# A change to a kernel

A Trainium2 kernel in Tile for eight cores. Each change is traced through the code before it is run; then its result is given, and at the end why.

## The inputs

From the reference program:

~~~python
D_MODEL = 1024
BATCH = 1
SEQ = 2048
DEPTH = 1
MIX_WIDTH = D_MODEL
HG_HEADS = 4
HG_DK = 128
HG_DV = 128
HG_KEY_WIDTH = HG_HEADS * HG_DK
HG_VAL_WIDTH = HG_HEADS * HG_DV
HG_CHUNK = 64
ATT_HEADS = 8
ATT_KV_HEADS = 2
ATT_GROUP = ATT_HEADS // ATT_KV_HEADS
ATT_HD = 64
ATT_Q_WIDTH = ATT_HEADS * ATT_HD
ATT_KV_WIDTH = ATT_KV_HEADS * ATT_HD
WINDOW = 128
ATT_BLOCK = 128
HG_COLS = 2 * HG_KEY_WIDTH + 2 * HG_VAL_WIDTH
ATT_COLS = ATT_Q_WIDTH + 2 * ATT_KV_WIDTH
IN_COLS = HG_COLS + ATT_COLS
D_FF = 2816
CONV_W = 3
EPS = 1e-6
kernel_name = "hymba_hgrn2_swa_sink_convffn"
_drawn_inputs = setup_float32
def setup_float32(seed: int = 0) -> dict:
    key = jax.random.key(0)
    ks = jax.random.split(key, 16)
    f32 = jnp.float32
    nrm = lambda k, shape, s: jax.random.normal(k, shape, f32) * s
    return {
        "x": jax.random.normal(ks[0], (BATCH, SEQ, D_MODEL), f32),
        "norm_mix_w": 1.0 + nrm(ks[1], (DEPTH, D_MODEL), 0.02),
        "w_in": nrm(ks[2], (DEPTH, D_MODEL, IN_COLS), D_MODEL ** -0.5),
        "b_attn": nrm(ks[3], (DEPTH, ATT_COLS), 0.02),
        "lb_logits": nrm(ks[4], (DEPTH + 1, HG_KEY_WIDTH), 0.1),
        "hg_norm_w": 1.0 + nrm(ks[5], (DEPTH, HG_DV), 0.02),
        "sinks": nrm(ks[6], (DEPTH, ATT_HEADS), 0.5),
        "w_out": nrm(ks[7], (DEPTH, MIX_WIDTH, D_MODEL), MIX_WIDTH ** -0.5),
        "norm_ffn_w": 1.0 + nrm(ks[8], (DEPTH, D_MODEL), 0.02),
        "w_gate": nrm(ks[9], (DEPTH, D_MODEL, D_FF), D_MODEL ** -0.5),
        "w_up": nrm(ks[10], (DEPTH, D_MODEL, D_FF), D_MODEL ** -0.5),
        "conv_w": nrm(ks[11], (DEPTH, CONV_W, D_FF), CONV_W ** -0.5),
        "conv_b": nrm(ks[12], (DEPTH, D_FF), 0.02),
        "w_down": nrm(ks[13], (DEPTH, D_FF, D_MODEL), D_FF ** -0.5),
        "final_norm_w": 1.0 + nrm(ks[14], (D_MODEL,), 0.02),
    }
def setup_float32(seed=0):
    import zlib
    import numpy as np
    out = dict(_drawn_inputs(seed))
    spreads = {}
    factors = {'norm_mix_w': 2.805,
     'b_attn': 12.252,
     'hg_norm_w': 5.616,
     'sinks': 64.0,
     'norm_ffn_w': 4.266,
     'conv_b': 5.941,
     'final_norm_w': 23.56}
    for name, (base, spread) in spreads.items():
        noise = np.random.default_rng([zlib.crc32(name.encode()), seed]).standard_normal(out[name].shape)
        drawn = base * np.exp(spread * noise) if base else spread * noise
        out[name] = __import__('jax').numpy.asarray(drawn.astype(out[name].dtype))
    for name, factor in factors.items():
        out[name] = (out[name] * factor).astype(out[name].dtype)
    return out
def setup_inputs():
    return {k: jnp.asarray(v).astype(jnp.bfloat16) for k, v in setup_float32(0).items()}
~~~

## The kernel

This version passes the check below.

~~~python
import numpy as np
import concourse.bass as bass
import concourse.tile as tile
from concourse import mybir
from concourse.masks import make_identity
F32 = mybir.dt.float32
BF = mybir.dt.bfloat16
U16 = mybir.dt.uint16
AF = mybir.ActivationFunctionType
OP = mybir.AluOpType
AX = mybir.AxisListType
P = 128
D = 1024
KO = 8
FF = 2816
NFT = 22
EPS = 1e-6
NEG = -1e30
GROUPS = [list(range(8))]
def input_shard_spec():
    return {}
def kernel(tc, ins, outs):
    nc = tc.nc
    from contextlib import ExitStack
    with ExitStack() as es:
        es.enter_context(tc.manual_schedule())
        build(tc, nc, ins, outs, es)
def build(tc, nc, ins, outs, es):
    from contextlib import ExitStack
    out = outs[0]
    x2 = ins["x"][0]
    pid = nc.partition_id()
    V, S, G, T = nc.vector, nc.scalar, nc.gpsimd, nc.tensor
    const = es.enter_context(tc.sbuf_pool(name="const", bufs=1))
    wpool = es.enter_context(tc.sbuf_pool(name="wpool", bufs=1))
    keep = es.enter_context(tc.sbuf_pool(name="keep", bufs=1))
    small = es.enter_context(tc.sbuf_pool(name="small", bufs=1))
    mm = es.enter_context(tc.psum_pool(name="mm", bufs=4))
    tr = es.enter_context(tc.psum_pool(name="tr", bufs=2))
    acc = es.enter_context(tc.psum_pool(name="acc", bufs=1))
    mixes = ExitStack()
    act = mixes.enter_context(tc.sbuf_pool(name="act", bufs=1))
    rot = mixes.enter_context(tc.sbuf_pool(name="rot", bufs=2))
    def mmt(name):
        return mm.tile([P, 512], F32, name=name, tag="mm")
    def trt(name):
        return tr.tile([P, 1024], BF, name=name, tag="tr")
    w_in = ins["w_in"][0].rearrange("(ko p) n -> p ko n", p=P)
    w_out = ins["w_out"][0].rearrange("(k p) n -> p k n", p=P)
    w_gate = ins["w_gate"][0].rearrange("(ko p) n -> p ko n", p=P)
    w_up = ins["w_up"][0].rearrange("(ko p) n -> p ko n", p=P)
    w_down = ins["w_down"][0].rearrange("(kt p) n -> p kt n", p=P)
    paced = []
    def wdma(dst, src, eng=None, depth=2):
        d = (eng or nc.sync).dma_start(dst, src)
        if len(paced) >= depth:
            tc.add_manual_dep(d.ins, paced[-depth].name,
                              mybir.DependencyInfo(mybir.DependencyClass.Sync, mybir.DependencyReason.DATA),
                              reason="pace")
        paced.append(d.ins)
    def wtile(name, tag, k=KO, n=512):
        return wpool.tile([P, k, n], BF, name=name, tag=tag)
    S.preload_act_table_set("natural_log_exp_and_others")
    R_NM, R_BA, R_LB = 0, 8, 14
    parA = const.tile([32, P], BF, name="parA")
    ba = ins["b_attn"][0]
    S.dma_start(parA[R_NM:R_NM + 8, :], ins["norm_mix_w"][0].rearrange("(r p) -> r p", p=P))
    S.dma_start(parA[R_LB:R_LB + 8, :], ins["lb_logits"][:, :].rearrange("l (r p) -> (l r) p", p=P))
    S.dma_start(parA[R_BA:R_BA + 4, :].rearrange("j (c d) -> j c d", c=2), ba[0:512].rearrange("(c j d) -> j c d", c=2, j=4))
    S.dma_start(parA[R_BA + 4:R_BA + 6, :], ba[512:768].rearrange("(r p) -> r p", p=P))
    xt0 = keep.tile([P, D], BF, name="xt0")
    xt1 = keep.tile([P, D], BF, name="xt1")
    xth = rot.tile([P, D], BF, name="xth", tag="pts")
    nc.sync.dma_start(xt0[:], x2[bass.ds(pid * 256, P), :])
    nc.sync.dma_start(xt1[:], x2[bass.ds(pid * 256 + 128, P), :])
    xtiles = [xth, xt0, xt1]
    w_f = wtile("w_f", "s0")
    nc.sync.dma_start(w_f[:, 0:4, :], w_in[:, 0:4, 512:1024])
    nc.sync.dma_start(w_f[:, 4:8, :], w_in[:, 4:8, 512:1024])
    prev = nc.snap((pid + 7) % 8)
    nc.sync.dma_start(xth[:], x2[bass.ds(prev * 256 + 128, P), :])
    ident = const.tile([P, P], BF, name="ident")
    make_identity(nc, ident[:])
    zrow = const.tile([P, 512], BF, name="zrow")
    V.memset(zrow[:], 0.0)
    ones1 = const.tile([1, P], BF, name="ones1")
    V.memset(ones1[:], 1.0)
    epsb = const.tile([P, 1], F32, name="epsb")
    V.memset(epsb[:], EPS)
    tab = np.zeros((8, 16), np.float32)
    for c in range(8):
        tab[c, :8] = (np.arange(8) < c).astype(np.float32)
        tab[c, 8] = 1.0 if c > 0 else 0.0
        tab[c, 9] = 0.0 if c > 0 else NEG
    tabd = nc.inline_tensor(tab, name="coretab")
    ct = const.tile([P, 16], F32, name="ct")
    G.dma_start(ct[:], tabd[bass.ds(pid, 1), :].broadcast_to([P, 16]))
    bv = const.tile([1, P], BF, name="bv")
    G.dma_start(bv[:], ba[640:768].unsqueeze(0))
    sink = const.tile([P, 8], BF, name="sink")
    G.dma_start(sink[:], ins["sinks"][:, :].broadcast_to([P, 8]))
    R_NF, R_CW, R_CB, R_HN = 0, 8, 74, 96
    parB = const.tile([P, P], BF, name="parB")
    G.dma_start(parB[R_NF:R_NF + 8, :], ins["norm_ffn_w"][0].rearrange("(r p) -> r p", p=P))
    G.dma_start(parB[R_CW:R_CW + 66, :], ins["conv_w"][0].rearrange("c (r p) -> (c r) p", p=P))
    G.dma_start(parB[R_CB:R_CB + 22, :], ins["conv_b"][0].rearrange("(r p) -> r p", p=P))
    G.dma_start(parB[R_HN:R_HN + 1, :], ins["hg_norm_w"][:, :])
    seg = const.tile([P, 2, 256], BF, name="seg")
    V.memset(seg[:], 1.0)
    V.memset(seg[:, :, 0:1], 0.0)
    cmask = const.tile([P, 512], BF, name="cmask")
    V.memset(cmask[:], 1.0)
    mb = const.tile([P, 256], BF, name="mb")
    V.memset(mb[:], 0.0)
    G.affine_select(out=mb[:, 0:P], in_=mb[:, 0:P], pattern=[[1, P]], compare_op=OP.is_ge,
                    fill=NEG, base=-1, channel_multiplier=-1)
    G.affine_select(out=mb[:, P:256], in_=mb[:, P:256], pattern=[[-1, P]], compare_op=OP.is_ge,
                    fill=NEG, base=0, channel_multiplier=1)
    G.affine_select(out=cmask[:], in_=cmask[:], pattern=[[0, 4], [1, P]], compare_op=OP.is_ge,
                    fill=0.0, base=0, channel_multiplier=-1)
    scs = []
    for t in range(2):
        sc = act.tile([P, 512], BF, name=f"sc{t}")
        G.memset(sc[:], 0.0)
        scs.append(sc)
    allst = act.tile([P, 8, 520], U16, name="allst")
    va = act.tile([P, 3, 2, 65], BF, name="va")
    V.memset(va[:, :, :, 64:65], 1.0)
    colls = ExitStack()
    cc1 = colls.enter_context(tc.collective(replica_groups=GROUPS, shared_outs=[allst[:]], sems=1))
    w_kv = wtile("w_kv", "h", KO, 256)
    wdma(w_kv[:], w_in[:, :, 2560:2816])
    w_aq = wpool.tile([P, KO, 4, 2, 64], BF, name="w_aq", tag="s3")
    for j in range(4):
        for c in range(2):
            c0 = 2048 + (c * 4 + j) * 64
            wdma(w_aq[:, :, j, c, :], w_in[:, :, c0:c0 + 64], depth=8)
    w_i = wtile("w_i", "s1")
    wdma(w_i[:], w_in[:, :, 1024:1536])
    w_q = wtile("w_q", "s2")
    wdma(w_q[:], w_in[:, :, 0:512])
    w_g = wtile("w_g", "s4")
    wdma(w_g[:], w_in[:, :, 1536:2048])
    wo = [wtile("wo0", "s5", 4, D), wtile("wo1", "s6", 4, D)]
    wdma(wo[1][:], w_out[:, 4:8, :])
    wdma(wo[0][:], w_out[:, 0:4, :])
    wu, wg_ = [], []
    def fchunk(lst, src, name, c, tag):
        n = min(512, FF - c * 512)
        t_ = wtile(f"{name}{c}", tag, KO, n)
        lst.append(t_)
        wdma(t_[:], src[:, :, c * 512:c * 512 + n])
    fchunk(wu, w_up, "u", 0, "s7")
    fchunk(wg_, w_gate, "g", 0, "s8")
    fchunk(wu, w_up, "u", 1, "s9")
    wm = mmt("warm")
    for _ in range(14):
        T.matmul(wm[:], lhsT=zrow[:, 0:P], rhs=zrow[:], start=True, stop=True)
    def rsqrt(dst, ssum, n, tag):
        ln = small.tile([P, dst.shape[1]], F32, name=f"ln_{tag}")
        S.activation(ln[:], ssum, AF.Ln, scale=1.0 / n, bias=epsb[:])
        S.activation(dst, ln[:], AF.Exp, scale=-0.5)
    uT = act.tile([P, KO, 384], BF, name="uT")
    pA_ps = trt("pA_ps")
    T.transpose(pA_ps[:, 0:22], parA[0:22, :], ident[0:22, 0:22])
    pA = const.tile([P, 32], F32, name="pA")
    ssx = {}
    for i in (1, 2, 0):
        ssx[i] = small.tile([P, 1], F32, name=f"ssx{i}")
    invx = {}
    def xstat(i):
        junk = rot.tile([P, D], BF, name="junk", tag="e" if i == 2 else "junkTrue", bufs=None if i == 2 else 1)
        if i == 2:
            V.tensor_tensor_reduce(junk[:], xtiles[i][:], xtiles[i][:], 1.0, 0.0, OP.mult, OP.add, ssx[i][:])
        else:
            S.activation(junk[:], xtiles[i][:], AF.Square, accum_out=ssx[i][:])
        invx[i] = small.tile([P, 1], F32, name=f"invx{i}")
        rsqrt(invx[i][:], ssx[i][:], D, f"x{i}")
    tps = {}
    def xtrans(i):
        xn = rot.tile([P, D], BF, name="xn", tag="xn")
        V.tensor_scalar(xn[:], xtiles[i][:], invx[i][:], None, OP.mult)
        tp = trt("xtp")
        for k in range(KO):
            T.transpose(tp[:, k * P:(k + 1) * P], xn[:, k * P:(k + 1) * P], ident[:])
        tps[i] = tp
    def xevac(i):
        V.tensor_tensor(uT[:, :, i * P:(i + 1) * P], tps[i][:].rearrange("p (k t) -> p k t", k=KO),
                        pA[:, R_NM:R_NM + 8].unsqueeze(2).broadcast_to([P, KO, P]), OP.mult)
    V.tensor_copy(pA[:, 0:22], pA_ps[:, 0:22])
    xstat(1)
    xtrans(1)
    xstat(2)
    xevac(1)
    xtrans(2)
    xevac(2)
    xstat(0)
    S.preload_act_table_set("exp_and_others")
    lbd = small.tile([P, 4], F32, name="lbd")
    V.tensor_tensor(lbd[:], pA[:, R_LB:R_LB + 4], pA[:, R_LB + 4:R_LB + 8], OP.subtract)
    bk8 = small.tile([P, 1], F32, name="bk8")
    V.tensor_scalar(bk8[:], pA[:, R_BA + 4:R_BA + 5], 0.125, None, OP.mult)
    lbt = small.tile([P, 4], F32, name="lbt")
    S.activation(lbt[:], lbd[:], AF.Tanh, scale=0.5)
    cs = small.tile([P, 4], F32, name="cs")
    ncs = small.tile([P, 4], F32, name="ncs")
    omc = small.tile([P, 4], F32, name="omc")
    V.tensor_scalar(cs[:], lbt[:], -0.25, 0.25, OP.mult, OP.add)
    V.tensor_scalar(cs[:], cs[:], 0.5 - 1.4e-5, None, OP.min)
    V.tensor_scalar(ncs[:], cs[:], -1.0, None, OP.mult)
    V.tensor_scalar(omc[:], cs[:], -1.0, 1.0, OP.mult, OP.add)
    uo = slice(128, 384)
    def projT(dst, wt, c0):
        for k in range(KO):
            T.matmul(dst, lhsT=wt[:, k, c0:c0 + P], rhs=uT[:, k, uo], start=(k == 0), stop=(k == KO - 1))
    def projN(ps, wt, c0, n, tok, stop=True):
        for k in range(KO):
            T.matmul(ps, lhsT=uT[:, k, tok], rhs=wt[:, k, c0:c0 + n], start=(k == 0), stop=(stop and k == KO - 1))
    def flat(t_):
        return t_.rearrange("p h t -> p (h t)")
    th = act.tile([P, 4, 256], F32, name="th")
    lf = act.tile([P, 4, 256], F32, name="lf")
    kk = act.tile([P, 4, 256], BF, name="kk")
    bc = act.tile([P, 4, 256], F32, name="bc")
    bcf = flat(bc[:])
    vh = act.tile([P, 2, 512], BF, name="vh")
    qh = act.tile([P, 4, 256], BF, name="qh")
    kT = act.tile([P, 384], BF, name="kT")
    qT = act.tile([P, 4, 256], BF, name="qT")
    gs = act.tile([P, 2, 512], BF, name="gs")
    mixT = act.tile([P, KO, 256], BF, name="mixT")
    kend = act.tile([P, 4, 256], BF, name="kend")
    pay = act.tile([P, 520], U16, name="pay")
    Q16 = act.tile([P, 4, 256], BF, name="Q16")
    K16 = act.tile([P, 4, 256], BF, name="K16")
    K32 = act.tile([P, 4, 256], BF, name="K32")
    qe = act.tile([P, 4, 256], BF, name="qe")
    def f_proj(g):
        ps = mmt("f_ps")
        for hh in range(2):
            projT(ps[:, hh * 256:hh * 256 + 256], w_f, (g * 2 + hh) * P)
        S.activation(th[:, g * 2:g * 2 + 2, :], ps[:].rearrange("p (h t) -> p h t", h=2), AF.Tanh, scale=0.5)
    def decay(h):
        G.tensor_scalar(kk[:, h, :], th[:, h, :], ncs[:, h:h + 1], cs[:, h:h + 1], OP.mult, OP.add)
        S.activation(lf[:, h, :], th[:, h, :], AF.Ln, scale=cs[:, h:h + 1], bias=omc[:, h:h + 1])
    def scan(g):
        V.tensor_tensor_scan(flat(bc[:, g * 2:g * 2 + 2, :]), flat(seg[:]), flat(lf[:, g * 2:g * 2 + 2, :]), 0.0,
                             OP.mult, OP.add)
    def v_proj(t):
        ps = mmt("v_ps")
        projN(ps[:], w_i, 0, 512, slice((t + 1) * P, (t + 2) * P))
        S.copy(vh[:, t, :], ps[:])
    def q_proj(g):
        ps = mmt("q_ps")
        for hh in range(2):
            projT(ps[:, hh * 256:hh * 256 + 256], w_q, (g * 2 + hh) * P)
        V.tensor_scalar(qh[:, g * 2:g * 2 + 2, :], ps[:].rearrange("p (h t) -> p h t", h=2), 128.0 ** -0.5, None, OP.mult)
    def g_proj(t):
        ps = mmt("g_ps")
        projN(ps[:], w_g, 0, 512, slice((t + 1) * P, (t + 2) * P))
        gt = rot.tile([P, 512], BF, name="gt", tag="gt")
        S.activation(gt[:], ps[:], AF.Tanh, scale=0.5)
        V.scalar_tensor_tensor(gs[:, t, :], gt[:], 1.0, ps[:], OP.add, OP.mult)
    def k_proj():
        ps = mmt("k_ps")
        for k in range(KO):
            T.matmul(ps[:, 0:384], lhsT=w_kv[:, k, 0:P], rhs=uT[:, k, :], start=(k == 0), stop=(k == KO - 1))
        V.tensor_scalar(kT[:], ps[:, 0:384], 0.125, bk8[:], OP.mult, OP.add)
    def va_proj():
        ps = mmt("va_ps")
        for i in range(3):
            projN(ps[:, i * P:(i + 1) * P], w_kv, P, P, slice(i * P, (i + 1) * P), stop=False)
            T.matmul(ps[:, i * P:(i + 1) * P], lhsT=ones1[:], rhs=bv[:], start=False, stop=True)
        V.tensor_copy(va[:, :, :, 0:64], ps[:, 0:384].rearrange("p (i c d) -> p i c d", i=3, c=2))
    def aq_proj(g):
        ps = mmt("aq_ps")
        for hh in range(2):
            for k in range(KO):
                T.matmul(ps[:, hh * 256:hh * 256 + 256], lhsT=w_aq[:, k, g * 2 + hh].rearrange("p c d -> p (c d)"),
                         rhs=uT[:, k, uo], start=(k == 0), stop=(k == KO - 1))
        for hh in range(2):
            j = g * 2 + hh
            if hh == 0:
                S.activation(qT[:, j, :], ps[:, hh * 256:hh * 256 + 256], AF.Identity, bias=pA[:, R_BA + j:R_BA + j + 1])
            else:
                V.tensor_scalar(qT[:, j, :], ps[:, hh * 256:hh * 256 + 256], pA[:, R_BA + j:R_BA + j + 1], None, OP.add)
    def kend_exp(g):
        ek = rot.tile([P, 2, 256], BF, name="ek", tag="gt")
        for hh in range(2):
            h = g * 2 + hh
            S.activation(ek[:, hh, :], bc[:, h, :], AF.Exp, scale=-1.0, bias=bc[:, h, 255:256])
        V.tensor_tensor(kend[:, g * 2:g * 2 + 2, :], ek[:], kk[:, g * 2:g * 2 + 2, :], OP.mult)
    kendT = act.tile([P, 1024], BF, name="kendT")
    def kend_T():
        ktp = trt("ktp")
        for h in range(4):
            for t in range(2):
                T.transpose(ktp[:, (h * 2 + t) * P:(h * 2 + t + 1) * P], kend[:, h, t * P:(t + 1) * P], ident[:])
        S.copy(kendT[:, 0:512], ktp[:, 0:512])
        V.tensor_copy(kendT[:, 512:1024], ktp[:, 512:1024])
    def state():
        st_ps = mmt("st_ps")
        for h in range(4):
            for t in range(2):
                T.matmul(st_ps[:, h * P:(h + 1) * P], lhsT=kendT[:, (h * 2 + t) * P:(h * 2 + t + 1) * P],
                         rhs=vh[:, t, h * P:(h + 1) * P], start=(t == 0), stop=(t == 1))
        S.copy(pay[:, 0:512].bitcast(BF), st_ps[:])
    def blk(ap, B):
        return ap.rearrange("p (n b) -> p n b", b=B)
    def ldiff(B):
        bv_ = blk(bcf, B)
        d = rot.tile([P, 1024], F32, name="d", tag="d")
        G.tensor_tensor(blk(d[:], B), bv_, bv_[:, :, B // 2 - 1:B // 2].broadcast_to([P, 1024 // B, B]), OP.subtract)
        return d
    def lexp(d, B):
        e = rot.tile([P, 1024], BF, name="e", tag="e")
        ev, dv, hB = blk(e[:], B), blk(d[:], B), B // 2
        S.activation(ev[:, :, 0:hB], dv[:, :, 0:hB], AF.Exp, scale=-1.0)
        S.activation(ev[:, :, hB:B], dv[:, :, hB:B], AF.Exp)
        return e
    def lmul(e, B, name):
        m = act.tile([P, 4, 256], BF, name=name)
        mv, ev, hB = blk(flat(m[:]), B), blk(e[:], B), B // 2
        V.tensor_tensor(mv[:, :, 0:hB], ev[:, :, 0:hB], blk(flat(kk[:]), B)[:, :, 0:hB], OP.mult)
        V.tensor_tensor(mv[:, :, hB:B], ev[:, :, hB:B], blk(flat(qh[:]), B)[:, :, hB:B], OP.mult)
        return m
    K32v = blk(flat(K32[:]), 32)
    def d16_():
        b16 = blk(bcf, 16)
        d16 = rot.tile([P, 1024], F32, name="d16", tag="d")
        G.tensor_tensor(blk(d16[:], 16), b16, b16[:, :, 7:8].broadcast_to([P, 64, 16]), OP.subtract)
        return d16
    def d32_():
        b32 = blk(bcf, 32)
        dB = rot.tile([P, 32, 16], F32, name="dB", tag="d")
        G.tensor_tensor(dB[:], b32[:, :, 0:16], b32[:, :, 23:24].broadcast_to([P, 32, 16]), OP.subtract)
        return dB
    def leaf_q(d16):
        e = rot.tile([P, 1024], BF, name="eq", tag="e")
        S.activation(e[:], d16[:], AF.Exp)
        V.tensor_tensor(flat(Q16[:]), e[:], flat(qh[:]), OP.mult)
    def leaf_k(d16):
        e = rot.tile([P, 1024], BF, name="ek16", tag="e")
        S.activation(e[:], d16[:], AF.Exp, scale=-1.0)
        V.tensor_tensor(flat(K16[:]), e[:], flat(kk[:]), OP.mult)
    def leaf_32(dB):
        e = rot.tile([P, 32, 16], BF, name="eB", tag="e")
        S.activation(e[:], dB[:], AF.Exp, scale=-1.0)
        V.tensor_tensor(K32v[:, :, 0:16], e[:], blk(flat(kk[:]), 32)[:, :, 0:16], OP.mult)
        V.tensor_copy(K32v[:, :, 16:32], blk(flat(K16[:]), 32)[:, :, 16:32])
    def from_start():
        e = rot.tile([P, 1024], BF, name="eqe", tag="e")
        S.activation(e[:], bcf, AF.Exp)
        V.tensor_tensor(flat(qe[:]), e[:], flat(qh[:]), OP.mult)
    sinkv = sink[:].rearrange("p (c j) -> p c j", c=2)
    ons = [act.tile([P, 8, 64], BF, name=f"on{t}") for t in range(2)]
    att = {}
    mb0 = const.tile([P, 256], BF, name="mb0")
    def a_scores(t, g):
        mbt = mb0 if t == 0 else mb
        mx = small.tile([P, 2, 2], F32, name=f"mx{t}{g}")
        pss = []
        for c in range(2):
            r = slice(c * 64, c * 64 + 64)
            ps = mmt("s_ps")
            T.matmul(ps[:], lhsT=ident[:], rhs=mbt[:].unsqueeze(1).broadcast_to([P, 2, 256]), start=True,
                     stop=False, skip_group_check=True)
            for jj in range(2):
                T.matmul(ps[:, jj * 256:jj * 256 + 256], lhsT=qT[r, g * 2 + jj, t * P:(t + 1) * P],
                         rhs=kT[r, t * P:t * P + 256], start=False, stop=True, skip_group_check=True)
            V.tensor_reduce(mx[:, c, :], ps[:].rearrange("p (h k) -> p h k", h=2), AX.X, OP.max)
            pss.append(ps)
        sk = sinkv[:, :, g * 2:g * 2 + 2]
        nm = small.tile([P, 2, 2], F32, name=f"nm{t}{g}")
        V.tensor_tensor(nm[:], mx[:], sk, OP.max)
        V.tensor_scalar(nm[:], nm[:], -1.0, None, OP.mult)
        es_ = small.tile([P, 2, 2], F32, name=f"es{t}{g}")
        V.tensor_tensor(es_[:], nm[:], sk, OP.add)
        pe_ = rot.tile([P, 2, 2, 256], BF, name="pe", tag="pe")
        for c in range(2):
            for jj in range(2):
                S.activation(pe_[:, c, jj, :], pss[c][:, jj * 256:jj * 256 + 256], AF.Exp, bias=nm[:, c, jj:jj + 1])
        S.activation(es_[:], es_[:], AF.Exp)
        att[t, g] = (pe_, es_)
    def a_out(t, g):
        pe_, es_ = att[t, g]
        ptp = trt("ptp")
        for c in range(2):
            for jj in range(2):
                for kb in range(2):
                    i = (c * 2 + jj) * 2 + kb
                    T.transpose(ptp[:, i * P:(i + 1) * P], pe_[:, c, jj, kb * P:(kb + 1) * P], ident[:])
        pts = rot.tile([P, 1024], BF, name="pts", tag="pts")
        S.copy(pts[:, 0:512], ptp[:, 0:512])
        V.tensor_copy(pts[:, 512:1024], ptp[:, 512:1024])
        att[t, g] = (pts, es_)
    def a_pv(t, g):
        pts, es_ = att[t, g]
        po = acc.tile([P, 2, 2, 65], F32, name="po", tag=f"o_ps{g}")
        for c in range(2):
            for jj in range(2):
                for kb in range(2):
                    i = (c * 2 + jj) * 2 + kb
                    T.matmul(po[:, c, jj, :], lhsT=pts[:, i * P:(i + 1) * P], rhs=va[:, t + kb, c, :], start=(kb == 0),
                             stop=(kb == 1), skip_group_check=True)
        sm = small.tile([P, 2, 2, 1], F32, name=f"sm{t}{g}")
        V.tensor_tensor(sm[:], po[:, :, :, 64:65], es_[:].unsqueeze(3), OP.add)
        V.reciprocal(sm[:], sm[:])
        V.tensor_tensor(ons[t][:].rearrange("p (c j) d -> p c j d", c=2)[:, :, g * 2:g * 2 + 2, :], po[:, :, :, 0:64],
                        sm[:].broadcast_to([P, 2, 2, 64]), OP.mult)
    def a_fin(t):
        tp = trt("otp")
        onf = ons[t][:].rearrange("p h d -> p (h d)")
        for k in range(4):
            T.transpose(tp[:, k * P:(k + 1) * P], onf[:, k * P:(k + 1) * P], ident[:])
        S.copy(mixT[:, 4:8, t * P:(t + 1) * P], tp[:, 0:512].rearrange("p (j t) -> p j t", j=4))
    def h_scores(t):
        ps = mmt("sc_ps")
        T.matmul(ps[:], lhsT=zrow[:, 0:P], rhs=zrow[:], start=True, stop=False, skip_group_check=True)
        for h in range(4):
            o = h * P
            tb = t * P
            T.matmul(ps[0:64, o + 64:o + P], lhsT=m128[:, h, tb:tb + 64], rhs=m128[:, h, tb + 64:tb + P],
                     start=False, stop=False, skip_group_check=True)
            for j in range(2):
                s0 = 64 * j
                T.matmul(ps[s0:s0 + 32, o + s0 + 32:o + s0 + 64], lhsT=m64[:, h, tb + s0:tb + s0 + 32],
                         rhs=m64[:, h, tb + s0 + 32:tb + s0 + 64], start=False, stop=False, skip_group_check=True)
            for j in range(4):
                s0 = 32 * j
                T.matmul(ps[s0:s0 + 16, o + s0:o + s0 + 16], lhsT=K16[:, h, tb + s0:tb + s0 + 16],
                         rhs=Q16[:, h, tb + s0:tb + s0 + 16], start=False, stop=False, skip_group_check=True,
                         tile_position=(0, s0))
                T.matmul(ps[s0:s0 + 32, o + s0 + 16:o + s0 + 32], lhsT=K32[:, h, tb + s0:tb + s0 + 32],
                         rhs=Q16[:, h, tb + s0 + 16:tb + s0 + 32], start=False, stop=(h == 3 and j == 3),
                         skip_group_check=True)
        V.copy_predicated(scs[t][:], cmask[:].bitcast(U16), ps[:])
    scx = act.tile([P, 512], BF, name="scx")
    def x_scores():
        x_ps = mmt("x_ps")
        for h in range(4):
            T.matmul(x_ps[:, h * P:(h + 1) * P], lhsT=m256[:, h, 0:P], rhs=m256[:, h, P:256], start=True, stop=True)
        S.copy(scx[:], x_ps[:])
    W = small.tile([P, 7, 4], F32, name="W")
    dgs = {}
    def weights():
        Lall = small.tile([P, 8, 4], F32, name="Lall")
        V.tensor_tensor(Lall[:], allst[:, :, 512:520].bitcast(F32), ct[:, 0:8].unsqueeze(2).broadcast_to([P, 8, 4]), OP.mult)
        suf = small.tile([P, 7, 4], F32, name="suf")
        V.tensor_copy(suf[:, 6, :], Lall[:, 7, :])
        for j in range(5, -1, -1):
            V.tensor_tensor(suf[:, j, :], suf[:, j + 1, :], Lall[:, j + 1, :], OP.add)
        S.activation(W[:], suf[:], AF.Exp)
        V.tensor_tensor(W[:], W[:], ct[:, 0:7].unsqueeze(2).broadcast_to([P, 7, 4]), OP.mult)
    def diags(h, eng, js, tag):
        t_ = rot.tile([P, len(js), P], BF, name="dg" + tag, tag="dg" + tag)
        for i, j in enumerate(js):
            eng.tensor_scalar(t_[:, i, :], ident[:], W[:, j, h:h + 1], None, OP.mult)
            dgs[h, j] = t_[:, i, :]
    Sin = act.tile([P, 512], BF, name="Sin")
    o_ps = []
    def state_in(si_ps, h):
        for j in range(7):
            T.matmul(si_ps[:, h * P:(h + 1) * P], lhsT=dgs[h, j], rhs=allst[:, j, h * P:(h + 1) * P].bitcast(BF),
                     start=(j == 0), stop=(j == 6))
    def intra(t):
        ps = acc.tile([P, 512], F32, name=f"o_ps{t}", tag=f"o_ps{t}")
        for h in range(4):
            T.matmul(ps[:, h * P:(h + 1) * P], lhsT=scs[t][:, h * P:(h + 1) * P], rhs=vh[:, t, h * P:(h + 1) * P],
                     start=(h == 0), stop=False, skip_group_check=True)
        if t == 1:
            for h in range(4):
                T.matmul(ps[:, h * P:(h + 1) * P], lhsT=scx[:, h * P:(h + 1) * P], rhs=vh[:, 0, h * P:(h + 1) * P],
                         start=False, stop=False, skip_group_check=True)
        o_ps.append(ps)
    def inter(t):
        for h in range(4):
            T.matmul(o_ps[t][:, h * P:(h + 1) * P], lhsT=qe[:, h, t * P:(t + 1) * P], rhs=Sin[:, h * P:(h + 1) * P],
                     start=False, stop=(h == 3), skip_group_check=True)
    def o_norm(t):
        sso = small.tile([P, 4], F32, name=f"sso{t}")
        for h in range(4):
            junk = rot.tile([P, D], BF, name="junk", tag="junkTrue", bufs=1)
            S.activation(junk[:, 0:P], o_ps[t][:, h * P:(h + 1) * P], AF.Square, accum_out=sso[:, h:h + 1])
        invo = small.tile([P, 4], F32, name=f"invo{t}")
        rsqrt(invo[:], sso[:], 128, f"o{t}")
        og = rot.tile([P, 512], BF, name="og", tag="gt")
        for h in range(4):
            V.scalar_tensor_tensor(og[:, h * P:(h + 1) * P], o_ps[t][:, h * P:(h + 1) * P], invo[:, h:h + 1],
                                   gs[:, t, h * P:(h + 1) * P], OP.mult, OP.mult)
        return og
    def o_T(t, og):
        otp = trt("otp")
        for h in range(4):
            T.transpose(otp[:, h * P:(h + 1) * P], og[:, h * P:(h + 1) * P], ident[:])
        V.tensor_scalar(mixT[:, 0:4, t * P:(t + 1) * P], otp[:, 0:512].rearrange("p (h t) -> p h t", h=4),
                        hnw[:], None, OP.mult)
    h_ps = {}
    def outproj(t, n, ks, first, last):
        if first:
            h_ps[t, n] = mmt("h_ps")
        for k in ks:
            T.matmul(h_ps[t, n][:], lhsT=mixT[:, k, t * P:(t + 1) * P], rhs=wo[k // 4][:, k % 4, n * 512:n * 512 + 512],
                     start=(first and k == ks[0]), stop=(last and k == ks[-1]))
    f_proj(0)
    f_proj(1)
    S.preload_act_table_set("natural_log_exp_and_others")
    xtrans(0)
    xevac(0)
    for h in range(4):
        decay(h)
    k_proj()
    va_proj()
    scan(0)
    scan(1)
    aq_proj(0)
    kend_exp(0)
    kend_exp(1)
    V.tensor_copy(pay[:, 512:520].bitcast(F32), bc[:, :, 255])
    d128 = ldiff(128)
    d64 = ldiff(64)
    V.tensor_copy(mb0[:, P:256], mb[:, P:256])
    V.tensor_scalar(mb0[:, 0:P], mb[:, 0:P], ct[:, 9:10], None, OP.add)
    aq_proj(1)
    v_proj(0)
    a_scores(0, 0)
    v_proj(1)
    e128 = lexp(d128, 128)
    kend_T()
    q_proj(0)
    state()
    q_proj(1)
    inc = cc1.remote_dma_broadcast_einops(allst[:], pay[:], remote_sem=cc1.sems[0], repeat="R p f -> S p R f")
    cc1.wait_inc(cc1.sems[0], inc, acquire=[allst[:]])
    colls.close()
    a_out(0, 0)
    e64 = lexp(d64, 64)
    d16 = d16_()
    m128 = lmul(e128, 128, "m128")
    a_scores(0, 1)
    m64 = lmul(e64, 64, "m64")
    leaf_q(d16)
    leaf_k(d16)
    dB = d32_()
    a_pv(0, 0)
    g_proj(0)
    leaf_32(dB)
    d256 = ldiff(256)
    a_out(0, 1)
    g_proj(1)
    S.preload_act_table_set("natural_log_exp_and_others")
    a_scores(1, 0)
    a_pv(0, 1)
    h_scores(0)
    a_fin(0)
    weights()
    for h in range(4):
        diags(h, G, (4, 5, 6), "b")
    from_start()
    e256 = lexp(d256, 256)
    a_out(1, 0)
    m256 = lmul(e256, 256, "m256")
    h_scores(1)
    for h in (0, 1):
        diags(h, V, (0, 1, 2, 3), "a")
    a_scores(1, 1)
    si_ps = tr.tile([P, 512], F32, name="si_ps", tag="tr")
    state_in(si_ps, 0)
    state_in(si_ps, 1)
    a_pv(1, 0)
    for h in (2, 3):
        diags(h, V, (0, 1, 2, 3), "a")
    x_scores()
    state_in(si_ps, 2)
    state_in(si_ps, 3)
    S.copy(Sin[:], si_ps[:])
    a_out(1, 1)
    intra(0)
    inter(0)
    og0 = o_norm(0)
    a_pv(1, 1)
    pB_ps = trt("pB_ps")
    T.transpose(pB_ps[:, 0:97], parB[0:97, :], ident[0:97, 0:97])
    pB = const.tile([P, P], F32, name="pB")
    V.tensor_copy(pB[:, 0:97], pB_ps[:, 0:97])
    hnw = const.tile([P, 1], F32, name="hnw")
    V.tensor_scalar(hnw[:], pB[:, R_HN:R_HN + 1], 0.5, None, OP.mult)
    a_fin(1)
    intra(1)
    inter(1)
    og1 = o_norm(1)
    AT, HG = (4, 5, 6, 7), (0, 1, 2, 3)
    outproj(0, 0, AT, True, False)
    outproj(0, 1, AT, True, False)
    o_T(0, og0)
    outproj(1, 0, AT, True, False)
    outproj(1, 1, AT, True, False)
    o_T(1, og1)
    hres = keep.tile([P, 2, D], F32, name="hres")
    vT = keep.tile([P, KO, 258], BF, name="vT")
    for t in range(2):
        ss2 = small.tile([P, 2], F32, name=f"ss2{t}")
        for n in range(2):
            ps = h_ps[t, n]
            outproj(t, n, HG, False, True)
            V.tensor_tensor(hres[:, t, n * 512:n * 512 + 512], ps[:], xtiles[t + 1][:, n * 512:n * 512 + 512], OP.add)
            junk = rot.tile([P, D], BF, name="junk", tag="junkTrue", bufs=1)
            S.activation(junk[:, 0:512], hres[:, t, n * 512:n * 512 + 512], AF.Square, accum_out=ss2[:, n:n + 1])
        ssum = small.tile([P, 1], F32, name=f"ssh{t}")
        V.tensor_tensor(ssum[:], ss2[:, 0:1], ss2[:, 1:2], OP.add)
        invh = small.tile([P, 1], F32, name=f"invh{t}")
        rsqrt(invh[:], ssum[:], D, f"h{t}")
        vn = rot.tile([P, D], BF, name="vn", tag="xn")
        V.tensor_scalar(vn[:, 0:512], hres[:, t, 0:512], invh[:], None, OP.mult)
        S.activation(vn[:, 512:1024], hres[:, t, 512:1024], AF.Copy, scale=invh[:])
        tp = trt("vtp")
        for k in range(KO):
            T.transpose(tp[:, k * P:(k + 1) * P], vn[:, k * P:(k + 1) * P], ident[:])
        for a in range(2):
            V.tensor_tensor(vT[:, a * 4:a * 4 + 4, 2 + t * P:2 + (t + 1) * P],
                            tp[:, a * 512:a * 512 + 512].rearrange("p (k t) -> p k t", k=4),
                            pB[:, R_NF + a * 4:R_NF + a * 4 + 4].unsqueeze(2).broadcast_to([P, 4, P]), OP.mult)
    S.preload_act_table_set("silu_and_others")
    hsend = keep.tile([P, 16], BF, name="hsend")
    V.tensor_copy(hsend[:].rearrange("p (k c) -> p k c", c=2), vT[:, :, 256:258])
    hall = keep.tile([P, 8, 16], BF, name="hall")
    with tc.collective(replica_groups=GROUPS, shared_outs=[hall[:]], sems=1) as cc:
        inc = cc.remote_dma_broadcast_einops(hall[:], hsend[:], remote_sem=cc.sems[0], repeat="R p f -> S p R f")
        cc.wait_inc(cc.sems[0], inc, acquire=[hall[:]])
    fchunk(wg_, w_gate, "g", 1, "s0")
    fchunk(wu, w_up, "u", 2, "s1")
    fchunk(wg_, w_gate, "g", 2, "s2")
    fchunk(wu, w_up, "u", 3, "s3")
    fchunk(wg_, w_gate, "g", 3, "s4")
    fchunk(wu, w_up, "u", 5, "h")
    fchunk(wu, w_up, "u", 4, "s6")
    wu[4], wu[5] = wu[5], wu[4]
    fchunk(wg_, w_gate, "g", 4, "s5")
    mixes.close()
    act = es.enter_context(tc.sbuf_pool(name="late", bufs=1, reuse_waits="tile"))
    rot = es.enter_context(tc.sbuf_pool(name="lrot", bufs=2, reuse_waits="tile"))
    upT = act.tile([P, NFT, 256], BF, name="upT")
    aT = act.tile([P, NFT, 256], BF, name="aT")
    fnw = act.tile([P, D], BF, name="fnw")
    wd = []
    AHEAD = 8
    def up(ft):
        wt = wu[ft // 4]
        c0 = (ft % 4) * P
        ps = mmt("up_ps")
        for k in range(KO):
            T.matmul(ps[:, 0:256], lhsT=wt[:, k, c0:c0 + P], rhs=vT[:, k, 2:258], start=(k == 0), stop=(k == KO - 1))
        S.copy(upT[:, ft, :], ps[:, 0:256])
    def gate(ft):
        wt = wg_[ft // 4]
        c0 = (ft % 4) * P
        ps = mmt("gate_ps")
        for k in range(KO):
            T.matmul(ps[:, 0:258], lhsT=wt[:, k, c0:c0 + P], rhs=vT[:, k, :], start=(k == 0), stop=(k == KO - 1))
        y = rot.tile([P, 256], F32, name="y", tag="y")
        S.activation(y[:], ps[:, 0:256], AF.Identity, scale=pB[:, R_CW + ft:R_CW + ft + 1],
                     bias=pB[:, R_CB + ft:R_CB + ft + 1])
        y2 = rot.tile([P, 256], F32, name="y2", tag="y2")
        V.scalar_tensor_tensor(y2[:], ps[:, 1:257], pB[:, R_CW + 22 + ft:R_CW + 23 + ft], y[:], OP.mult, OP.add)
        y3 = rot.tile([P, 256], F32, name="y3", tag="y3")
        V.scalar_tensor_tensor(y3[:], ps[:, 2:258], pB[:, R_CW + 44 + ft:R_CW + 45 + ft], y2[:], OP.mult, OP.add)
        return y3
    def gate_fin(ft, y3):
        sg = rot.tile([P, 256], BF, name="sg", tag="sg")
        S.activation(sg[:], y3[:], AF.Silu)
        G.tensor_tensor(aT[:, ft, :], sg[:], upT[:, ft, :], OP.mult)
    def dchunk(c, tag):
        n = 4 if c < 5 else 2
        t_ = wtile(f"d{c}", tag, n, D)
        wdma(t_[:], w_down[:, c * 4:c * 4 + n, :])
        wd.append(t_)
    for ft in range(AHEAD):
        up(ft)
        if ft == 3:
            fchunk(wg_, w_gate, "g", 5, "s7")
    V.tensor_scalar(vT[:, :, 0:2].unsqueeze(1), hall[:, bass.ds(prev, 1), :].rearrange("p r (k c) -> p r k c", c=2),
                    ct[:, 8:9], None, OP.mult)
    nc.sync.dma_start(fnw[:], ins["final_norm_w"][:].unsqueeze(0).broadcast_to([P, D]))
    frees = {0: [(0, "s9")], 4: [(1, "s8")], 8: [(2, "s0"), (3, "s1")], 12: [(4, "s2")], 16: [(5, "s3")]}
    pend = []
    for ft in range(NFT):
        for c, tag in frees.get(ft, ()):
            dchunk(c, tag)
        pend.append((ft, gate(ft)))
        if ft + AHEAD < NFT:
            up(ft + AHEAD)
        if len(pend) > 1:
            gate_fin(*pend.pop(0))
    gate_fin(*pend.pop(0))
    S.preload_act_table_set("natural_log_exp_and_others")
    outv = out[0].rearrange("(r t p) n -> t p r n", t=2, p=P)
    for t in range(2):
        ss2 = small.tile([P, 2], F32, name=f"ssf2{t}")
        pss = [mmt("d_ps0"), mmt("d_ps1")]
        for n in range(2):
            for k in range(NFT):
                T.matmul(pss[n][:], lhsT=aT[:, k, t * P:(t + 1) * P], rhs=wd[k // 4][:, k % 4, n * 512:n * 512 + 512],
                         start=(k == 0), stop=(k == NFT - 1))
            V.tensor_tensor(hres[:, t, n * 512:n * 512 + 512], pss[n][:], hres[:, t, n * 512:n * 512 + 512], OP.add)
            junk = rot.tile([P, 512], BF, name="junk", tag="junk", bufs=1)
            S.activation(junk[:], hres[:, t, n * 512:n * 512 + 512], AF.Square, accum_out=ss2[:, n:n + 1])
        ssum = small.tile([P, 1], F32, name=f"ssf{t}")
        V.tensor_tensor(ssum[:], ss2[:, 0:1], ss2[:, 1:2], OP.add)
        invf = small.tile([P, 1], F32, name=f"invf{t}")
        rsqrt(invf[:], ssum[:], D, f"f{t}")
        fin = act.tile([P, D], BF, name=f"fin{t}")
        V.scalar_tensor_tensor(fin[:], hres[:, t, :], invf[:], fnw[:], OP.mult, OP.mult)
        rv = act.tile([P, 8, D], BF, name=f"rv{t}")
        with tc.collective(replica_groups=GROUPS, shared_outs=[rv[:]], sems=1) as cc:
            inc = cc.remote_dma_broadcast_einops(rv[:], fin[:], remote_sem=cc.sems[0], repeat="R p f -> S p R f")
            cc.wait_inc(cc.sems[0], inc, acquire=[rv[:]])
        nc.sync.dma_start(outv[t], rv[:])
~~~

## The check

Each version is built for the chip and then run in the instruction-level simulator with its race detector on. The run must end, and the outputs must be finite and agree with the reference within bounds. A version can fail by a data race, a semaphore race, a deadlock, NaN or inf, wrong values, a read of memory that it has not written, or a refusal by the build. The simulator fills memory that was never written with NaN and refuses most reads of bytes that still belong to an earlier tile. Tile gives a tile its slot at its first write; tiles of one tag take their slots in the order in which the code first writes them, while other ready work may be reordered; a deadlock over slots is found when the kernel is built.

## Change 1, to the kernel above

~~~diff
--- before.py
+++ after.py
@@ -154,8 +154,10 @@
     fchunk(wg_, w_gate, "g", 0, "s8")
     fchunk(wu, w_up, "u", 1, "s9")
     wm = mmt("warm")
-    for _ in range(14):
-        T.matmul(wm[:], lhsT=zrow[:, 0:P], rhs=zrow[:], start=True, stop=True)
+    def warm(n):
+        for _ in range(n):
+            T.matmul(wm[:], lhsT=zrow[:, 0:P], rhs=zrow[:], start=True, stop=True)
+    warm(8)
     def rsqrt(dst, ssum, n, tag):
         ln = small.tile([P, dst.shape[1]], F32, name=f"ln_{tag}")
         S.activation(ln[:], ssum, AF.Ln, scale=1.0 / n, bias=epsb[:])
@@ -164,6 +166,7 @@
     pA_ps = trt("pA_ps")
     T.transpose(pA_ps[:, 0:22], parA[0:22, :], ident[0:22, 0:22])
     pA = const.tile([P, 32], F32, name="pA")
+    warm(4)
     ssx = {}
     for i in (1, 2, 0):
         ssx[i] = small.tile([P, 1], F32, name=f"ssx{i}")
@@ -187,12 +190,12 @@
     def xevac(i):
         V.tensor_tensor(uT[:, :, i * P:(i + 1) * P], tps[i][:].rearrange("p (k t) -> p k t", k=KO),
                         pA[:, R_NM:R_NM + 8].unsqueeze(2).broadcast_to([P, KO, P]), OP.mult)
+    xstat(1)
+    xstat(2)
     V.tensor_copy(pA[:, 0:22], pA_ps[:, 0:22])
-    xstat(1)
     xtrans(1)
-    xstat(2)
+    xtrans(2)
     xevac(1)
-    xtrans(2)
     xevac(2)
     xstat(0)
     S.preload_act_table_set("exp_and_others")
@@ -205,10 +208,12 @@
     cs = small.tile([P, 4], F32, name="cs")
     ncs = small.tile([P, 4], F32, name="ncs")
     omc = small.tile([P, 4], F32, name="omc")
+    nsink = small.tile([P, 8], BF, name="nsink")
     V.tensor_scalar(cs[:], lbt[:], -0.25, 0.25, OP.mult, OP.add)
     V.tensor_scalar(cs[:], cs[:], 0.5 - 1.4e-5, None, OP.min)
     V.tensor_scalar(ncs[:], cs[:], -1.0, None, OP.mult)
     V.tensor_scalar(omc[:], cs[:], -1.0, 1.0, OP.mult, OP.add)
+    V.tensor_scalar(nsink[:], sink[:], -1.0, None, OP.mult)
     uo = slice(128, 384)
     def projT(dst, wt, c0):
         for k in range(KO):
@@ -318,7 +323,7 @@
         S.activation(ev[:, :, 0:hB], dv[:, :, 0:hB], AF.Exp, scale=-1.0)
         S.activation(ev[:, :, hB:B], dv[:, :, hB:B], AF.Exp)
         return e
-    def lmul(e, B, name):
+    def lmul(e, B, name, V=V):
         m = act.tile([P, 4, 256], BF, name=name)
         mv, ev, hB = blk(flat(m[:]), B), blk(e[:], B), B // 2
         V.tensor_tensor(mv[:, :, 0:hB], ev[:, :, 0:hB], blk(flat(kk[:]), B)[:, :, 0:hB], OP.mult)
@@ -351,8 +356,9 @@
     def from_start():
         e = rot.tile([P, 1024], BF, name="eqe", tag="e")
         S.activation(e[:], bcf, AF.Exp)
-        V.tensor_tensor(flat(qe[:]), e[:], flat(qh[:]), OP.mult)
+        G.tensor_tensor(flat(qe[:]), e[:], flat(qh[:]), OP.mult)
     sinkv = sink[:].rearrange("p (c j) -> p c j", c=2)
+    nsinkv = nsink[:].rearrange("p (c j) -> p c j", c=2)
     ons = [act.tile([P, 8, 64], BF, name=f"on{t}") for t in range(2)]
     att = {}
     mb0 = const.tile([P, 256], BF, name="mb0")
@@ -372,8 +378,7 @@
             pss.append(ps)
         sk = sinkv[:, :, g * 2:g * 2 + 2]
         nm = small.tile([P, 2, 2], F32, name=f"nm{t}{g}")
-        V.tensor_tensor(nm[:], mx[:], sk, OP.max)
-        V.tensor_scalar(nm[:], nm[:], -1.0, None, OP.mult)
+        V.scalar_tensor_tensor(nm[:], mx[:], -1.0, nsinkv[:, :, g * 2:g * 2 + 2], OP.mult, OP.min)
         es_ = small.tile([P, 2, 2], F32, name=f"es{t}{g}")
         V.tensor_tensor(es_[:], nm[:], sk, OP.add)
         pe_ = rot.tile([P, 2, 2, 256], BF, name="pe", tag="pe")
@@ -503,10 +508,10 @@
             T.matmul(h_ps[t, n][:], lhsT=mixT[:, k, t * P:(t + 1) * P], rhs=wo[k // 4][:, k % 4, n * 512:n * 512 + 512],
                      start=(first and k == ks[0]), stop=(last and k == ks[-1]))
     f_proj(0)
+    xtrans(0)
     f_proj(1)
+    xevac(0)
     S.preload_act_table_set("natural_log_exp_and_others")
-    xtrans(0)
-    xevac(0)
     for h in range(4):
         decay(h)
     k_proj()
@@ -523,82 +528,82 @@
     V.tensor_scalar(mb0[:, 0:P], mb[:, 0:P], ct[:, 9:10], None, OP.add)
     aq_proj(1)
     v_proj(0)
+    kend_T()
     a_scores(0, 0)
     v_proj(1)
-    e128 = lexp(d128, 128)
-    kend_T()
-    q_proj(0)
     state()
-    q_proj(1)
     inc = cc1.remote_dma_broadcast_einops(allst[:], pay[:], remote_sem=cc1.sems[0], repeat="R p f -> S p R f")
     cc1.wait_inc(cc1.sems[0], inc, acquire=[allst[:]])
     colls.close()
+    e128 = lexp(d128, 128)
+    d16 = d16_()
+    a_scores(0, 1)
+    q_proj(0)
+    e64 = lexp(d64, 64)
+    dB = d32_()
     a_out(0, 0)
-    e64 = lexp(d64, 64)
-    d16 = d16_()
+    a_scores(1, 0)
+    q_proj(1)
+    a_pv(0, 0)
+    a_out(0, 1)
+    leaf_k(d16)
     m128 = lmul(e128, 128, "m128")
-    a_scores(0, 1)
     m64 = lmul(e64, 64, "m64")
     leaf_q(d16)
-    leaf_k(d16)
-    dB = d32_()
-    a_pv(0, 0)
+    d256 = ldiff(256)
     g_proj(0)
+    a_pv(0, 1)
+    a_scores(1, 1)
     leaf_32(dB)
-    d256 = ldiff(256)
-    a_out(0, 1)
+    a_out(1, 0)
     g_proj(1)
     S.preload_act_table_set("natural_log_exp_and_others")
-    a_scores(1, 0)
-    a_pv(0, 1)
+    a_pv(1, 0)
     h_scores(0)
-    a_fin(0)
     weights()
     for h in range(4):
         diags(h, G, (4, 5, 6), "b")
+    a_out(1, 1)
+    a_fin(0)
+    h_scores(1)
+    e256 = lexp(d256, 256)
+    m256 = lmul(e256, 256, "m256", G)
     from_start()
-    e256 = lexp(d256, 256)
-    a_out(1, 0)
-    m256 = lmul(e256, 256, "m256")
-    h_scores(1)
+    a_pv(1, 1)
     for h in (0, 1):
         diags(h, V, (0, 1, 2, 3), "a")
-    a_scores(1, 1)
     si_ps = tr.tile([P, 512], F32, name="si_ps", tag="tr")
     state_in(si_ps, 0)
     state_in(si_ps, 1)
-    a_pv(1, 0)
+    x_scores()
     for h in (2, 3):
         diags(h, V, (0, 1, 2, 3), "a")
-    x_scores()
+    a_fin(1)
+    intra(0)
+    intra(1)
     state_in(si_ps, 2)
     state_in(si_ps, 3)
     S.copy(Sin[:], si_ps[:])
-    a_out(1, 1)
-    intra(0)
     inter(0)
-    og0 = o_norm(0)
-    a_pv(1, 1)
+    inter(1)
     pB_ps = trt("pB_ps")
     T.transpose(pB_ps[:, 0:97], parB[0:97, :], ident[0:97, 0:97])
+    AT, HG = (4, 5, 6, 7), (0, 1, 2, 3)
+    outproj(0, 0, AT, True, False)
+    outproj(0, 1, AT, True, False)
+    outproj(1, 0, AT, True, False)
+    outproj(1, 1, AT, True, False)
+    og0 = o_norm(0)
     pB = const.tile([P, P], F32, name="pB")
     V.tensor_copy(pB[:, 0:97], pB_ps[:, 0:97])
     hnw = const.tile([P, 1], F32, name="hnw")
     V.tensor_scalar(hnw[:], pB[:, R_HN:R_HN + 1], 0.5, None, OP.mult)
-    a_fin(1)
-    intra(1)
-    inter(1)
+    o_T(0, og0)
     og1 = o_norm(1)
-    AT, HG = (4, 5, 6, 7), (0, 1, 2, 3)
-    outproj(0, 0, AT, True, False)
-    outproj(0, 1, AT, True, False)
-    o_T(0, og0)
-    outproj(1, 0, AT, True, False)
-    outproj(1, 1, AT, True, False)
     o_T(1, og1)
     hres = keep.tile([P, 2, D], F32, name="hres")
     vT = keep.tile([P, KO, 258], BF, name="vT")
-    for t in range(2):
+    def residual(t):
         ss2 = small.tile([P, 2], F32, name=f"ss2{t}")
         for n in range(2):
             ps = h_ps[t, n]
@@ -606,6 +611,8 @@
             V.tensor_tensor(hres[:, t, n * 512:n * 512 + 512], ps[:], xtiles[t + 1][:, n * 512:n * 512 + 512], OP.add)
             junk = rot.tile([P, D], BF, name="junk", tag="junkTrue", bufs=1)
             S.activation(junk[:, 0:512], hres[:, t, n * 512:n * 512 + 512], AF.Square, accum_out=ss2[:, n:n + 1])
+        return ss2
+    def h_norm(t, ss2):
         ssum = small.tile([P, 1], F32, name=f"ssh{t}")
         V.tensor_tensor(ssum[:], ss2[:, 0:1], ss2[:, 1:2], OP.add)
         invh = small.tile([P, 1], F32, name=f"invh{t}")
@@ -613,6 +620,8 @@
         vn = rot.tile([P, D], BF, name="vn", tag="xn")
         V.tensor_scalar(vn[:, 0:512], hres[:, t, 0:512], invh[:], None, OP.mult)
         S.activation(vn[:, 512:1024], hres[:, t, 512:1024], AF.Copy, scale=invh[:])
+        return vn
+    def h_T(t, vn):
         tp = trt("vtp")
         for k in range(KO):
             T.transpose(tp[:, k * P:(k + 1) * P], vn[:, k * P:(k + 1) * P], ident[:])
@@ -620,7 +629,25 @@
             V.tensor_tensor(vT[:, a * 4:a * 4 + 4, 2 + t * P:2 + (t + 1) * P],
                             tp[:, a * 512:a * 512 + 512].rearrange("p (k t) -> p k t", k=4),
                             pB[:, R_NF + a * 4:R_NF + a * 4 + 4].unsqueeze(2).broadcast_to([P, 4, P]), OP.mult)
+    vn0 = h_norm(0, residual(0))
+    ssq1 = residual(1)
+    h_T(0, vn0)
+    vn1 = h_norm(1, ssq1)
     S.preload_act_table_set("silu_and_others")
+    AHEAD = 8
+    up_ps = {}
+    def up_half(ft, t):
+        wt = wu[ft // 4]
+        c0 = (ft % 4) * P
+        if t == 0 and ft % 2 == 0:
+            up_ps[ft // 2] = mmt("up_ps")
+        o = (ft % 2) * 256 + t * P
+        for k in range(KO):
+            T.matmul(up_ps[ft // 2][:, o:o + P], lhsT=wt[:, k, c0:c0 + P], rhs=vT[:, k, 2 + t * P:2 + (t + 1) * P],
+                     start=(k == 0), stop=(k == KO - 1), skip_group_check=True)
+    for ft in range(AHEAD):
+        up_half(ft, 0)
+    h_T(1, vn1)
     hsend = keep.tile([P, 16], BF, name="hsend")
     V.tensor_copy(hsend[:].rearrange("p (k c) -> p k c", c=2), vT[:, :, 256:258])
     hall = keep.tile([P, 8, 16], BF, name="hall")
@@ -643,7 +670,6 @@
     aT = act.tile([P, NFT, 256], BF, name="aT")
     fnw = act.tile([P, D], BF, name="fnw")
     wd = []
-    AHEAD = 8
     def up(ft):
         wt = wu[ft // 4]
         c0 = (ft % 4) * P
@@ -675,7 +701,9 @@
         wdma(t_[:], w_down[:, c * 4:c * 4 + n, :])
         wd.append(t_)
     for ft in range(AHEAD):
-        up(ft)
+        up_half(ft, 1)
+        if ft % 2:
+            S.copy(upT[:, ft - 1:ft + 1, :], up_ps[ft // 2][:].rearrange("p (f t) -> p f t", f=2))
         if ft == 3:
             fchunk(wg_, w_gate, "g", 5, "s7")
     V.tensor_scalar(vT[:, :, 0:2].unsqueeze(1), hall[:, bass.ds(prev, 1), :].rearrange("p r (k c) -> p r k c", c=2),
~~~

### Trace

1. Hunks, in order.
   - Warm-up: 14 matmuls become 8 + 4, bank `wm`.
   - Prologue: `xstat(1)`, `xstat(2)` precede the `pA` copy; both `xtrans` precede both `xevac` (tags tr, xn).
   - `nsink` [P,8] BF is added in `small`.
   - `lmul` takes an engine; `from_start` multiplies on `G`.
   - `nm` becomes one `scalar_tensor_tensor`.
   - `xtrans(0)`/`xevac(0)` go around `f_proj(1)`.
   - The main sequence is reordered (tags e, d, pe, pts, gt, dga, dgb, tr, mm, o_ps0, o_ps1).
   - The tail splits into `residual`, `h_norm`, `h_T`.
   - `up_half` puts two features and both token halves in one mm bank; four paired copies fill `upT`.

2. Warm-up: does `wm` survive its later writes? `warm(4)` follows `pA_ps`, a tr tile. The next mm tile is in `f_proj(0)`. `wm` takes no evacuation, and matmuls complete in program order. Closed.

3. Prologue, tag tr with two slots: `pA_ps`, `xtp`(1), `xtp`(2). The third needs `pA_ps` read. `V.tensor_copy(pA[:, 0:22], pA_ps[:, 0:22])` comes before both scalings on V and waits only for the transpose. `xtp`(0) needs `xevac(1)`, which is earlier on V. Tag xn: the third `xn` needs the transposes of `xn`(1), earlier on T. `f_proj` reads columns 128:384 only, so `xevac(0)` may come later; `k_proj` and `va_proj`, which read columns 0:128, follow it.

4. `nsink`: who writes it before the read? `V.tensor_scalar(nsink[:], sink[:], -1.0, ...)` does, after the `sink` DMA, a tracked tile. `(mx * -1) min (-sink)` equals `-max(mx, sink)`, and negating a bf16 value is exact. Both tensor inputs are SBUF [P,2,2] operands starting at partition 0. Values agree.

5. GPSIMD products: `kk`, `qh`, `e256`, `eqe` and the outputs are all SBUF, so the no-PSUM rule holds. Could `G` form a cycle through dgb? There are two slots and four tiles. `diags(2, G)` waits for `state_in(si_ps, 0)`, and h=3 for `state_in(si_ps, 1)`; `m256` then follows on G. `x_scores`, the reader of `m256`, stands on T after both `state_in` calls. Those calls need V's dga tiles h=0,1, which need only `W`. No cycle.

6. Tag d, two slots: d128, d64, d16, dB, d256. d16 needs the exponentials of `lexp(d128, 128)`, issued before it. dB needs `lexp(d64, 64)`, also before. d256 needs both `leaf_k` and `leaf_q` exponentials, both before `ldiff(256)`. Closed in the written order.

7. Tag e, two slots (`rot` has `bufs=2`). First writes in code order: junk (free long before), e128, e64, ek16, eq, eB, e256, eqe. After `e128 = lexp(d128, 128)` and `e64 = lexp(d64, 64)` both slots are held. Their only readers are `m128 = lmul(e128, ...)` and `m64 = lmul(e64, ...)`. The changed order is `leaf_k(d16)`, then `m128`, then `m64`, then `leaf_q(d16)`. So is a slot free when `leaf_k` writes ek16?
   - `S.activation(e[:], d16[:], AF.Exp, scale=-1.0)` needs e128's slot, which is released only after the two V products of `m128`.
   - `V.tensor_tensor(flat(K16[:]), e[:], flat(kk[:]), OP.mult)` needs that activation.
   - The `m128` products are written on V after this K16 product.
   - In written order: S waits for V's `m128`; V stands at K16 and waits for S. That is a closed cycle. No earlier line reads e128 or e64.
   Before the change `m128` and `m64` preceded `leaf_q` and `leaf_k`, so at most two e tiles were live.

8. Could reordering open the cycle? The `m128` products are ready there: `kk`, `qh` from both `q_proj` calls, and e128 exist. A scheduler free to lift them over the K16 product would escape. The kernel, however, enters `tc.manual_schedule()` for the whole build, which by its name keeps the written order on each engine. Its body is not printed. VectorE's queue is strict FIFO, so nothing on the chip would lift them either.

9. Other tags.
   - pe: (0,0), (0,1), `a_out(0,0)`, (1,0), `a_out(0,1)`, (1,1); never three live.
   - pts: `a_pv(0,0)` precedes `a_out(0,1)`; `a_pv(0,1)` precedes `a_out(1,0)`; `a_pv(1,0)` precedes `a_out(1,1)`.
   - o_ps0: `a_pv(0,0)`, `a_pv(1,0)`, `intra(0)`. o_ps1: `a_pv(0,1)`, `a_pv(1,1)`, `intra(1)`. Each is read before the next is written.
   - tr: `si_ps` holds one slot from `state_in(0)` to `S.copy(Sin[:], si_ps[:])`; only the `otp` of `a_fin(1)` comes between, in the other. `pB_ps` follows the copy.
   - `scx` is copied before `intra(1)` reads it.

10. `up_half`: four `up_ps` tiles take the four mm slots once the `h_ps` tiles are read in `residual(0)` and `residual(1)`. `start` at k=0 clears bits over the whole 2 KiB bank, but each 128-column group ends before the next starts, and finished data is not cleared. ft=0: columns 0:128 (t=0), 128:256 (t=1); ft=1: 256:384, 384:512. The copy after odd ft reads all 512. No mm tile is asked for before the copies. `vT` columns 2:130 come from `h_T(0)`, 130:258 from `h_T(1)`. "s7" is refilled at ft=3, after the last read of `wu[0]`. Closed.

11. Tail: `h_norm(1)` uses Ln and Exp before the silu preload. Two `vn` tiles fit xn, and `hsend` follows `h_T(1)`. Closed.

12. Weighing: the places other than tag e close on printed lines. In step 7 three e tiles are wanted with two slots, and the needed release stands behind its own waiter on V. With the written order kept, this holds on every schedule and would be met in the build, before any race or value could matter. The remaining doubt is whether the builder lifts `m128`. The forecast is a slot deadlock at `leaf_k`.

Verdict before the run: it deadlocks (chance of passing: 22 in 100).

### Result

The version deadlocked.

~~~text
concourse.bass_interp.DeadlockException: Deadlock detected!
Tile ek16_686 (needed by I-687, InstActivation from kernel.py::349) is waiting for a slot of tag 'e' of pool 'rot' (bufs=2); all of that tag's slots are held by e_561, e_605.
Tile d_698 (needed by I-699, InstTensorTensor from kernel.py::318) is waiting for a slot of tag 'd' (without tag= or offset=, a tile's tag is its name) of pool 'rot' (bufs=2); all of that tag's slots are held by d16_564, dB_608.
Tile u4_1268 (needed by I-1269, InstDMACopy from kernel.py::55) is waiting for a slot of tag 's6' of pool 'wpool' (bufs=1); all of that tag's slots are held by wo1_235.
If the tiles on a line above must be live at the same time, raise bufs= for their tag or give some of them another tag.
Core 0, ins I-688, InstTensorTensor from kernel.py::350 deadlocked waiting for instruction I-687, InstActivation from kernel.py::349 to complete in instruction I-688
Core 0, ins I-690, InstTensorTensor from kernel.py::329 deadlocked waiting for instruction I-688, InstTensorTensor from kernel.py::350 to start in instruction I-690
Core 0, ins I-691, InstTensorTensor from kernel.py::330 deadlocked waiting for instruction I-690, InstTensorTensor from kernel.py::329 to start in instruction I-691
Core 0, ins I-693, InstTensorTensor from kernel.py::329 deadlocked waiting for instruction I-691, InstTensorTensor from kernel.py::330 to start in instruction I-693
Core 0, ins I-694, InstTensorTensor from kernel.py::330 deadlocked waiting for instruction I-693, InstTensorTensor from kernel.py::329 to start in instruction I-694
Core 0, ins I-696, InstActivation from kernel.py::345 deadlocked waiting for instruction I-687, InstActivation from kernel.py::349 to start in instruction I-696
Core 0, ins I-697, InstTensorTensor from kernel.py::346 deadlocked waiting for instruction I-696, InstActivation from kernel.py::345 to complete in instruction I-697
[cut]
~~~

## Trying a fix

Step 7 found this fault. `ek16_686` is the activation I-687, and `e_561` and `e_605` are its e128 and e64. I-688 is the K16 product, and I-690, the first `m128` product, waits behind it. `d_698`, the tile of `ldiff(256)`, is held up downstream. This repair frees e128 first.

~~~diff
--- before.py
+++ after.py
@@ -547,6 +547,6 @@
     a_pv(0, 0)
     a_out(0, 1)
+    m128 = lmul(e128, 128, "m128")
     leaf_k(d16)
-    m128 = lmul(e128, 128, "m128")
     m64 = lmul(e64, 64, "m64")
     leaf_q(d16)
~~~

With `m128` first, its products need only e128, `kk` and `qh`, so ek16 gets a slot; the K16 product then frees that slot for eq. The K16 product waits only for ek16's activation. `ldiff(256)` still follows both readers of d16. eB, e256 and eqe each find an older tile already read. The `wo1` line looks like downstream waiting for `outproj`. The remaining risk is a second fault in the reordered tail or in the paired `up_ps` banks. Chance of passing: 87 in 100.

The patched version passed the check.

The run confirms that with `m128` before `leaf_k(d16)` the build finds no slot deadlock and the values hold; the patched version was not run on a chip. The patch cures the fault for the check and keeps the rest of the change. It gives up `leaf_k` ahead of `m128`: the exponential into ek16 now waits for both `m128` products. Placing `leaf_k(d16)` after `m64` would also free a slot first.

## Why change 1 failed

The rule that decides the case is that a rotating tag has as many slots as its `bufs` (the pool's, unless the tile call gives its own), and a slot is released only after its tile's last access, here the last read. It comes from `bufs=2` and the message. The written order is kept, as "to start" in the message shows, and `tc.manual_schedule()` fits that. Before the change both `lmul` calls stood ahead of `leaf_q(d16)` and `leaf_k(d16)`, which protected these lines.

On a chip. The build stops while the instructions are being ordered, so no program exists and nothing reaches a chip.

The trace in hindsight. Step 7 decided it, and the message bears it out.

Step 8 left open whether the builder might lift `m128`, since the body of `manual_schedule` is not printed. The result settles that for this kernel: the message has the `m128` product waiting for the K16 product to start.

The patched version passed with the rest of the change in place, so the closures that steps 5, 6, 9 and 10 found on the slots and on the four `up_ps` banks hold in the check.

To carry over. When calls are reordered under a kept written order, replay each rotating tag's first writes against its slot count, and check that for each new tile the accesses of the holder whose slot it takes, reads and writes, do not stand, through an engine's order or through what they wait for, behind the new tile's first write or an instruction that waits on it.
